# Expert feed-forward weight split: whole-chunk double buffering replaced by half-chunk units in four slots

A Trainium2 kernel in raw Bass, reviewed for correctness before it was run.

## The reference

~~~python
import math
import jax, jax.numpy as jnp
from jax import lax
import numpy as np
D_MODEL = 1024
BATCH = 1
SEQ = 128
DEPTH = 2
DEC_BATCH = 1
DEC_SEQ = 512
PAST_LEN = 128
GRID_W = 64
ROPE_BASE = 10000.0
EPS = 1e-6
Q_BLOCK = 128
DA_HEADS = 4
DA_DH = 64
DA_OUT = DA_HEADS * 2 * DA_DH
MLA_HEADS = 8
MLA_Q_RANK = 256
MLA_KV_RANK = 128
MLA_NOPE = 64
MLA_ROPE = 32
MLA_V = 64
MLA_OUT = MLA_HEADS * MLA_V
SWA_HEADS = 8
SWA_KV_HEADS = 2
SWA_DH = 64
WINDOW = 128
W_BLOCK = 128
SWA_OUT = SWA_HEADS * SWA_DH
IN_SIZES = (DA_OUT, DA_OUT, DA_OUT, MLA_Q_RANK, MLA_KV_RANK, MLA_ROPE,
            SWA_HEADS * SWA_DH, SWA_KV_HEADS * SWA_DH, SWA_KV_HEADS * SWA_DH)
IN_COLS = 3 * DA_OUT + MLA_Q_RANK + MLA_KV_RANK + MLA_ROPE + SWA_HEADS * SWA_DH + 2 * SWA_KV_HEADS * SWA_DH
N_EXPERTS = 16
EXPERT_FF = 1024
CAPACITY_FACTOR = 2
kernel_name = 'hybrid_flow_prefix_diffmla_swa_ec'
def rms_norm(x, g):
    xf = x.astype(jnp.float32)
    y = xf * lax.rsqrt(jnp.mean(xf * xf, axis=-1, keepdims=True) + EPS)
    return y.astype(x.dtype) * g
def axial_rope(n_tokens, rot_dim):
    rows = n_tokens // GRID_W
    row = jnp.repeat(jnp.arange(rows, dtype=jnp.float32), GRID_W)
    col = jnp.tile(jnp.arange(GRID_W, dtype=jnp.float32), rows)
    n_freq = rot_dim // 4
    inv = ROPE_BASE ** (-jnp.arange(n_freq, dtype=jnp.float32) / n_freq)
    ang = jnp.concatenate([row[:, None] * inv, col[:, None] * inv], axis=-1)
    return jnp.cos(ang), jnp.sin(ang)
def apply_rope(x, cs):
    cos, sin = cs
    xf = x.astype(jnp.float32).reshape(x.shape[:-1] + (x.shape[-1] // 2, 2))
    x1, x2 = xf[..., 0], xf[..., 1]
    c = cos[None, :, None, :]
    s = sin[None, :, None, :]
    out = jnp.stack([x1 * c - x2 * s, x1 * s + x2 * c], axis=-1).reshape(x.shape)
    return out.astype(x.dtype)
def _q_blocks(t):
    B, S = t.shape[0], t.shape[1]
    return t.reshape((B, S // Q_BLOCK, Q_BLOCK) + t.shape[2:]).swapaxes(0, 1)
def _unblock(o):
    o = o.swapaxes(0, 1)
    return o.reshape((o.shape[0], o.shape[1] * o.shape[2]) + o.shape[3:])
def softmax_attention(q, k, v, scale, sink=None):
    def one(qb):
        s = jnp.einsum('bqhd,bkhd->bhqk', qb, k).astype(jnp.float32) * scale
        if sink is None:
            p = jax.nn.softmax(s, axis=-1)
        else:
            sk = jnp.broadcast_to(sink.astype(jnp.float32)[None, :, None, None], s.shape[:-1] + (1,))
            p = jax.nn.softmax(jnp.concatenate([s, sk], axis=-1), axis=-1)[..., :-1]
        return jnp.einsum('bhqk,bkhd->bqhd', p.astype(v.dtype), v)
    return _unblock(lax.map(one, _q_blocks(q)))
def diff_attention(q1, q2, k1, k2, v, lam, scale):
    def one(qs):
        b1, b2 = qs
        a1 = jax.nn.softmax(jnp.einsum('bqhd,bkhd->bhqk', b1, k1).astype(jnp.float32) * scale, axis=-1)
        a2 = jax.nn.softmax(jnp.einsum('bqhd,bkhd->bhqk', b2, k2).astype(jnp.float32) * scale, axis=-1)
        return jnp.einsum('bhqk,bkhd->bqhd', (a1 - lam * a2).astype(v.dtype), v)
    return _unblock(lax.map(one, (_q_blocks(q1), _q_blocks(q2))))
def window_attention(q, k, v, ck, cv, sink, scale):
    B, N, Hq, dh = q.shape
    Hkv = k.shape[2]
    G = Hq // Hkv
    nb = N // W_BLOCK
    qb = q.reshape(B, nb, W_BLOCK, Hkv, G, dh)
    pad = ((0, 0), (W_BLOCK, W_BLOCK), (0, 0), (0, 0))
    kp, vp = jnp.pad(k, pad), jnp.pad(v, pad)
    idx = jnp.arange(nb)[:, None] * W_BLOCK + jnp.arange(3 * W_BLOCK)[None, :]
    kb, vb = kp[:, idx], vp[:, idx]
    qpos = jnp.arange(N).reshape(nb, W_BLOCK)
    kpos = idx - W_BLOCK
    valid = ((jnp.abs(qpos[:, :, None] - kpos[:, None, :]) <= WINDOW)
             & (kpos[:, None, :] >= 0) & (kpos[:, None, :] < N))
    s_loc = jnp.einsum('bnqhgd,bnjhd->bnhgqj', qb, kb).astype(jnp.float32) * scale
    s_loc = jnp.where(valid[None, :, None, None], s_loc, -jnp.inf)
    s_ctx = jnp.einsum('bnqhgd,bchd->bnhgqc', qb, ck).astype(jnp.float32) * scale
    s_sink = jnp.broadcast_to(sink.astype(jnp.float32).reshape(Hkv, G)[None, None, :, :, None, None],
                              s_loc.shape[:-1] + (1,))
    p = jax.nn.softmax(jnp.concatenate([s_loc, s_ctx, s_sink], axis=-1), axis=-1)
    n_loc = s_loc.shape[-1]
    p_loc = p[..., :n_loc].astype(v.dtype)
    p_ctx = p[..., n_loc:-1].astype(v.dtype)
    o = jnp.einsum('bnhgqj,bnjhd->bnqhgd', p_loc, vb) + jnp.einsum('bnhgqc,bchd->bnqhgd', p_ctx, cv)
    return o.reshape(B, N, Hq, dh)
def mixing_sublayer(h, p, layer, ctx, rope):
    B, S, D = h.shape
    latent = ctx is not None
    offs = np.cumsum(IN_SIZES)[:-1].tolist()
    da_q, da_k, da_v, m_q, m_kv, m_kr, s_q, s_k, s_v = jnp.split(h @ p['w_in'], offs, axis=-1)
    q = da_q.reshape(B, S, DA_HEADS, 2, DA_DH)
    q1, q2 = q[..., 0, :], q[..., 1, :]
    k_own = da_k.reshape(B, S, DA_HEADS, 2 * DA_DH)
    v_own = da_v.reshape(B, S, DA_HEADS, 2 * DA_DH)
    if latent:
        rope64, rope32 = rope
        q1, q2 = apply_rope(q1, rope64), apply_rope(q2, rope64)
        k_lat = jnp.concatenate([apply_rope(k_own[..., :DA_DH], rope64),
                                 apply_rope(k_own[..., DA_DH:], rope64)], axis=-1)
        k_all = jnp.concatenate([ctx[0], k_lat], axis=1)
        v_all = jnp.concatenate([ctx[1], v_own], axis=1)
    else:
        k_all, v_all = k_own, v_own
    lam_init = 0.8 - 0.6 * math.exp(-0.3 * layer)
    lam = (jnp.exp(jnp.sum((p['da_lq1'] * p['da_lk1']).astype(jnp.float32)))
           - jnp.exp(jnp.sum((p['da_lq2'] * p['da_lk2']).astype(jnp.float32))) + lam_init)
    o = diff_attention(q1, q2, k_all[..., :DA_DH], k_all[..., DA_DH:], v_all, lam, DA_DH ** -0.5)
    o_da = (rms_norm(o, p['da_subln']) * (1.0 - lam_init)).reshape(B, S, DA_OUT)
    cq = (rms_norm(m_q, p['mla_q_norm']) @ p['mla_w_qb']).reshape(B, S, MLA_HEADS, MLA_NOPE + MLA_ROPE)
    q_nope, q_rope = cq[..., :MLA_NOPE], cq[..., MLA_NOPE:]
    ckv_own = rms_norm(m_kv, p['mla_kv_norm'])
    kr_own = m_kr
    if latent:
        q_rope = apply_rope(q_rope, rope32)
        kr_lat = apply_rope(kr_own[:, :, None, :], rope32)[:, :, 0]
        ckv_all = jnp.concatenate([ctx[2], ckv_own], axis=1)
        kr_all = jnp.concatenate([ctx[3], kr_lat], axis=1)
    else:
        ckv_all, kr_all = ckv_own, kr_own
    Sk = ckv_all.shape[1]
    kv = (ckv_all @ p['mla_w_kvb']).reshape(B, Sk, MLA_HEADS, MLA_NOPE + MLA_V)
    k_m = jnp.concatenate([kv[..., :MLA_NOPE],
                           jnp.broadcast_to(kr_all[:, :, None, :], (B, Sk, MLA_HEADS, MLA_ROPE))], axis=-1)
    q_m = jnp.concatenate([q_nope, q_rope], axis=-1)
    o_mla = softmax_attention(q_m, k_m, kv[..., MLA_NOPE:], (MLA_NOPE + MLA_ROPE) ** -0.5).reshape(B, S, MLA_OUT)
    q_s = s_q.reshape(B, S, SWA_HEADS, SWA_DH)
    k_s = s_k.reshape(B, S, SWA_KV_HEADS, SWA_DH)
    v_s = s_v.reshape(B, S, SWA_KV_HEADS, SWA_DH)
    if latent:
        o = window_attention(apply_rope(q_s, rope64), apply_rope(k_s, rope64), v_s,
                             ctx[4], ctx[5], p['swa_sink'], SWA_DH ** -0.5)
    else:
        G = SWA_HEADS // SWA_KV_HEADS
        o = softmax_attention(q_s, jnp.repeat(k_s, G, axis=2), jnp.repeat(v_s, G, axis=2),
                              SWA_DH ** -0.5, p['swa_sink'])
    o_swa = o.reshape(B, S, SWA_OUT)
    g_da, g_mla, g_swa = jnp.split(jax.nn.sigmoid(h @ p['w_gate']), 3, axis=-1)
    merged = (g_da * (o_da @ p['w_br_da']) + g_mla * (o_mla @ p['w_br_mla'])
              + g_swa * (o_swa @ p['w_br_swa']))
    own = (k_own, v_own, ckv_own, kr_own, k_s, v_s)
    return merged @ p['w_o'], own
def expert_choice_ffn(h, w_router, w1, w3, w2):
    B, S, D = h.shape
    n_tok = B * S
    cap = CAPACITY_FACTOR * n_tok // N_EXPERTS
    xt = h.reshape(n_tok, D)
    aff = jax.nn.softmax((xt @ w_router).astype(jnp.float32), axis=-1)
    g, idx = lax.top_k(aff.T, cap)
    xe = xt[idx]
    hid = jax.nn.silu(jnp.einsum('ecd,edf->ecf', xe, w1)) * jnp.einsum('ecd,edf->ecf', xe, w3)
    ye = jnp.einsum('ecf,efd->ecd', hid, w2) * g[..., None].astype(h.dtype)
    out = jnp.zeros_like(xt).at[idx.reshape(-1)].add(ye.reshape(-1, D))
    return out.reshape(B, S, D)
def trunk_layer(x, mod, p, layer, ctx, rope):
    shift1, scale1, gate1, shift2, scale2, gate2 = jnp.split(mod, 6, axis=-1)
    h = rms_norm(x, p['norm1']) * (1.0 + scale1) + shift1
    mixed, own = mixing_sublayer(h, p, layer, ctx, rope)
    x = x + gate1 * mixed
    h = rms_norm(x, p['norm2']) * (1.0 + scale2) + shift2
    x = x + gate2 * expert_choice_ffn(h, p['w_router'], p['w_ff1'], p['w_ff3'], p['w_ff2'])
    return x, own
def setup_inputs(seed: int = 0) -> dict:
    key = jax.random.key(seed)
    ks = iter(jax.random.split(key, 48))
    def nrm(shape, scale):
        return jax.random.normal(next(ks), shape, jnp.float32) * scale
    def gain(shape):
        return 1.0 + nrm(shape, 0.05)
    D = D_MODEL
    return {
        'x_prompt': nrm((BATCH, SEQ, D), 1.0),
        'x_sample': nrm((DEC_BATCH, DEC_SEQ, D), 1.0),
        'cache_da_k': nrm((DEC_BATCH, DEPTH, PAST_LEN, DA_HEADS, 2 * DA_DH), 1.0),
        'cache_da_v': nrm((DEC_BATCH, DEPTH, PAST_LEN, DA_HEADS, 2 * DA_DH), 1.0),
        'cache_mla_ckv': nrm((DEC_BATCH, DEPTH, PAST_LEN, MLA_KV_RANK), 1.0),
        'cache_mla_krope': nrm((DEC_BATCH, DEPTH, PAST_LEN, MLA_ROPE), 1.0),
        'cache_swa_k': nrm((DEC_BATCH, DEPTH, PAST_LEN, SWA_KV_HEADS, SWA_DH), 1.0),
        'cache_swa_v': nrm((DEC_BATCH, DEPTH, PAST_LEN, SWA_KV_HEADS, SWA_DH), 1.0),
        'c': nrm((DEC_BATCH, D), 1.0),
        'c_ctx': nrm((D,), 1.0),
        'w_ada': nrm((DEPTH, D, 6 * D), 0.5 * D ** -0.5),
        'b_ada': nrm((DEPTH, 6 * D), 0.01),
        'norm1': gain((DEPTH, D)),
        'norm2': gain((DEPTH, D)),
        'w_in': nrm((DEPTH, D, IN_COLS), D ** -0.5),
        'da_lq1': nrm((DEPTH, DA_DH), 0.1),
        'da_lk1': nrm((DEPTH, DA_DH), 0.1),
        'da_lq2': nrm((DEPTH, DA_DH), 0.1),
        'da_lk2': nrm((DEPTH, DA_DH), 0.1),
        'da_subln': gain((DEPTH, 2 * DA_DH)),
        'mla_q_norm': gain((DEPTH, MLA_Q_RANK)),
        'mla_w_qb': nrm((DEPTH, MLA_Q_RANK, MLA_HEADS * (MLA_NOPE + MLA_ROPE)), MLA_Q_RANK ** -0.5),
        'mla_kv_norm': gain((DEPTH, MLA_KV_RANK)),
        'mla_w_kvb': nrm((DEPTH, MLA_KV_RANK, MLA_HEADS * (MLA_NOPE + MLA_V)), MLA_KV_RANK ** -0.5),
        'swa_sink': nrm((DEPTH, SWA_HEADS), 0.5),
        'w_gate': nrm((DEPTH, D, 3 * D), D ** -0.5),
        'w_br_da': nrm((DEPTH, DA_OUT, D), DA_OUT ** -0.5),
        'w_br_mla': nrm((DEPTH, MLA_OUT, D), MLA_OUT ** -0.5),
        'w_br_swa': nrm((DEPTH, SWA_OUT, D), SWA_OUT ** -0.5),
        'w_o': nrm((DEPTH, D, D), D ** -0.5),
        'w_router': nrm((DEPTH, D, N_EXPERTS), D ** -0.5),
        'w_ff1': nrm((DEPTH, N_EXPERTS, D, EXPERT_FF), D ** -0.5),
        'w_ff3': nrm((DEPTH, N_EXPERTS, D, EXPERT_FF), D ** -0.5),
        'w_ff2': nrm((DEPTH, N_EXPERTS, EXPERT_FF, D), EXPERT_FF ** -0.5),
        'final_norm': gain((D,)),
    }
def reference(x_prompt, x_sample, cache_da_k, cache_da_v, cache_mla_ckv, cache_mla_krope,
              cache_swa_k, cache_swa_v, c, c_ctx, w_ada, b_ada, norm1, norm2, w_in,
              da_lq1, da_lk1, da_lq2, da_lk2, da_subln, mla_q_norm, mla_w_qb, mla_kv_norm,
              mla_w_kvb, swa_sink, w_gate, w_br_da, w_br_mla, w_br_swa, w_o, w_router,
              w_ff1, w_ff3, w_ff2, final_norm):
    n_lat = x_sample.shape[1]
    rope = (axial_rope(n_lat, DA_DH), axial_rope(n_lat, MLA_ROPE))
    xp, xs = x_prompt, x_sample
    new = [[], [], [], [], [], []]
    for l in range(DEPTH):
        p = {'norm1': norm1[l], 'norm2': norm2[l], 'w_in': w_in[l],
             'da_lq1': da_lq1[l], 'da_lk1': da_lk1[l], 'da_lq2': da_lq2[l], 'da_lk2': da_lk2[l],
             'da_subln': da_subln[l], 'mla_q_norm': mla_q_norm[l], 'mla_w_qb': mla_w_qb[l],
             'mla_kv_norm': mla_kv_norm[l], 'mla_w_kvb': mla_w_kvb[l], 'swa_sink': swa_sink[l],
             'w_gate': w_gate[l], 'w_br_da': w_br_da[l], 'w_br_mla': w_br_mla[l],
             'w_br_swa': w_br_swa[l], 'w_o': w_o[l], 'w_router': w_router[l],
             'w_ff1': w_ff1[l], 'w_ff3': w_ff3[l], 'w_ff2': w_ff2[l]}
        mod_ctx = (jax.nn.silu(c_ctx) @ w_ada[l] + b_ada[l])[None, None, :]
        xp, own = trunk_layer(xp, mod_ctx, p, l, None, None)
        for i in range(6):
            new[i].append(own[i])
        mod_lat = (jax.nn.silu(c) @ w_ada[l] + b_ada[l])[:, None, :]
        ctx = (cache_da_k[:, l], cache_da_v[:, l], cache_mla_ckv[:, l], cache_mla_krope[:, l],
               cache_swa_k[:, l], cache_swa_v[:, l])
        xs, _ = trunk_layer(xs, mod_lat, p, l, ctx, rope)
    y_prompt = rms_norm(xp, final_norm)
    y_sample = rms_norm(xs, final_norm)
    return (y_prompt, y_sample, jnp.stack(new[0], axis=1), jnp.stack(new[1], axis=1),
            jnp.stack(new[2], axis=1), jnp.stack(new[3], axis=1), jnp.stack(new[4], axis=1),
            jnp.stack(new[5], axis=1))
_drawn_inputs = setup_inputs
def setup_inputs(seed=0):
    import zlib
    import numpy as np
    out = dict(_drawn_inputs(seed))
    spreads = {}
    factors = {'cache_mla_ckv': 6.365,
     'cache_mla_krope': 8.0,
     'cache_swa_k': 4.6,
     'cache_swa_v': 4.112,
     'b_ada': 3.718,
     'norm2': 3.752,
     'da_lq1': 7.302,
     'da_lk1': 8.0,
     'da_lq2': 7.545,
     'da_lk2': 6.676,
     'da_subln': 6.313,
     'mla_q_norm': 8.0,
     'swa_sink': 8.0}
    for name, (base, spread) in spreads.items():
        noise = np.random.default_rng([zlib.crc32(name.encode()), seed]).standard_normal(out[name].shape)
        drawn = base * np.exp(spread * noise) if base else spread * noise
        out[name] = __import__('jax').numpy.asarray(drawn.astype(out[name].dtype))
    for name, factor in factors.items():
        out[name] = (out[name] * factor).astype(out[name].dtype)
    return out
~~~

## The kernel before

This version passed the check below.

Parts that the change does not touch are left out, as marked.

~~~python
import math
from contextlib import ExitStack
import numpy as np
import concourse.bass as bass
from concourse import mybir
FP32 = mybir.dt.float32
FP32R = mybir.dt.float32r
ALU = mybir.AluOpType
ACT = mybir.ActivationFunctionType
AX = mybir.AxisListType
P = 128
D = 1024
KT = D // P
DEPTH = 2
NLAT, NPR, NCTX = 512, 128, 128
T = NLAT + NPR
TT = T // P
PRT = TT - 1
LT = NLAT // P
KEYS = NLAT + NCTX + NPR
KEY_TILES = KEYS // P
GRID_W = 64
ROPE_BASE = 10000.0
EPS = 1e-6
DA_H, DH = 4, 64
QR, KVR, MROPE, MNOPE, MV, MH = 256, 128, 32, 64, 64, 8
MQ = MNOPE + MROPE
SW_H, SW_KV = 8, 2
BR = 512
IN_COLS = 3 * BR + QR + KVR + MROPE + SW_H * DH + 2 * SW_KV * DH
MLA_AT = 3 * BR
SWQ_AT = MLA_AT + QR + KVR + MROPE
SWK_AT = SWQ_AT + SW_H * DH
SWV_AT = SWK_AT + SW_KV * DH
NE, FF = 16, 1024
CAP_L, CAP_P = 2 * NLAT // NE, 2 * NPR // NE
CAP = CAP_L + CAP_P
PAIRS = NE // 2
SLOTS_P = NE * CAP_P
NEG = -1.0e30
RING = 6
HALF = 4
CHUNK = HALF * 512
# ... lines 44 to 49 left out
CONST, CONST_COLS = _layout([
    ("ident", P), ("swap", P), ("swap32", MROPE), ("ones", P), ("mask_before", P), ("mask_after", P),
    ("iota", CAP_L), ("cos64", NLAT), ("sin64", NLAT), ("cos32", NLAT), ("sin32", NLAT)])
ROWS, NROWS = _layout([
# ... lines 54 to 112 left out
CHUNKS = layer_chunks()
FIRST = {}
for _i, _c in enumerate(CHUNKS):
    FIRST.setdefault(_c[0], _i)
N_DENSE = len(CHUNKS)
PAIR_CHUNKS = 2 * 12
LAYER_CHUNKS = N_DENSE + PAIRS * PAIR_CHUNKS
PAIR_SLOT = N_DENSE % RING
# ... lines 121 to 128 left out
DA_N, SW_N, MLA_N = TT * DA_H, TT * SW_H, TT * MH
PAIR_MM, PAIR_T, PAIR_O = 8, 5, 8
MM, _mm_dense = _turns([
    ("ada", 12), ("norm1", 1), ("da_q", 4), ("da_k", 4), ("da_rot", 8), ("da_v", TT), ("da_s", 2 * DA_N),
    ("da_out", 16), ("mla_in", 4), ("mla_norm", 2), ("kr_rot", 1), ("mla_v", KEY_TILES),
    ("mla_heads", MLA_N + 3 * MH), ("mla_out", 16), ("sw_q", 4), ("sw_k", 1), ("sw_rot", 5), ("sw_v", TT),
    ("sw_s", SW_N), ("sw_out", 16), ("o", 8), ("norm2", 1), ("router", 1), ("gather_p", 2),
    ("pairs", 0)])
MM["combine_p"] = _mm_dense + PAIRS * PAIR_MM
MM_LAYER = MM["combine_p"] + 1
MM_USES = [(MM_LAYER + 1) // 2, MM_LAYER // 2]
T_BEFORE = TT
TR, _t_dense = _turns([
    ("cols", 1), ("ada", 1), ("da_ctx", 1), ("da_new", 1), ("da", DA_N + TT), ("mla_ctx", 1), ("mla_new", 1),
    ("mla", MLA_N + TT), ("sw_ctx", 1), ("sw_new", 1), ("sw", SW_N + TT), ("h_tok", TT), ("aff", 1),
    ("pos", 1), ("hot_p", 1), ("pairs", 0)])
T_LAYER = _t_dense + PAIRS * PAIR_T
OO, _o_dense = _turns([("da", DA_N), ("mla", MLA_N), ("sw", SW_N), ("pairs", 0)])
O_LAYER = _o_dense + PAIRS * PAIR_O
O_USES = [O_LAYER // 2, O_LAYER // 2]
assert O_LAYER % 2 == 0 and _o_dense % 2 == 0
AF0, AF1, BF0, BF1, AO, BO = range(6)
USED_PAIR = PAIR_CHUNKS - 6
G0, G1 = 5, 6
def job_turn(q, last):
    return MM["pairs"] + 2 + (q if q < BO else (5 if last else 7))
def mla_s(i):
    h, t = divmod(i, TT)
    return MM["mla_heads"] + 3 + h * (TT + 3) + t + (3 if t >= 2 and h < MH - 1 else 0)
def mla_prep(h):
    return MM["mla_heads"] + (0 if h == 0 else 3 + (h - 1) * (TT + 3) + 2)
def t_order(n, per_tile, every):
    p, o, at = {}, {}, 0
    for s in range(n + 2):
        if 1 <= s <= n:
            p[s - 1] = at
            at += 1
        if every and s >= per_tile + 3 and (s - 3) % per_tile == 0:
            o[(s - 3) // per_tile - 1] = at
            at += 1
    for t in range(TT):
        if t not in o:
            o[t] = at
            at += 1
    return p, o
DA_TP, DA_TO = t_order(DA_N, DA_H, True)
SW_TP, SW_TO = t_order(SW_N, SW_H, True)
MLA_TP, MLA_TO = t_order(MLA_N, MH, False)
NEW_STORES = 4
SMALL_LOADS = 15
NM_LAYER = 2 * DA_N + MLA_N + SW_N
PER_LAYER = {
# ... lines 181 to 183 left out
def build(nc, a):
    ctx = ExitStack()
    with ctx:
        place = {}
        def sb(name, shape):
# ... lines 189 to 193 left out
            return t
        def rounded(name, host, at, shape):
            return nc.alloc_sbuf_tensor_at(name, shape, FP32R, offset=place[host] + 4 * at)
        ARENA = 53184
        arena_at = (nc.sbuf_base + 31) // 32 * 32
        ctx.enter_context(nc.sbuf_tensor("arena", [P, ARENA], FP32))
        place["end"] = 0
        def sem(name):
            return ctx.enter_context(nc.semaphore(name))
# ... lines 203 to 207 left out
        SCRATCH = 15872
# ... lines 209 to 243 left out
        ones = c_("ones")
        da_q, da_k = view(0, 4, T), view(2560, 4, KEYS)
        da_v = view(5632, KEY_TILES, 512)
        da_o = view(8704, 2, 512)
        da_p = [[view(9728 + (2 * i + m) * T, T) for m in range(2)] for i in range(2)]
        da_ctx = view(9728, 512)
        cq, ckv = view(0, 2, T), view(1280, KEYS)
        ml_v = view(2048, KEY_TILES, 512)
        ml_q = [view(5120 + i * T, T) for i in range(2)]
        ml_k = [view(6400 + i * KEYS, KEYS) for i in range(2)]
        ml_otok = view(7936, TT, 512)
        ml_p = [view(10496 + i * T, T) for i in range(2)]
        ml_o = view(2048, 4, T)
        sw_q, sw_kraw = view(0, 4, T), view(2560, KEYS)
        sw_k = view(3328, 2, KEYS)
        sw_v = view(4864, KEY_TILES, SW_KV * DH)
        sw_o = view(5632, 2, 512)
        sw_p = [view(6656 + i * 512, 512) for i in range(2)]
        ada_row = view(0, 6 * D)
        xe_p = view(0, KT, SLOTS_P)
        ye_ptok = view(0, 2, D)
        w_lo = [rounded(f"w_lo{i}", "scratch", 2048 + i * CHUNK, [P, HALF, 512]) for i in range(2)]
        w_hi = [rounded(f"w_hi{i}", "h", i * CHUNK, [P, HALF, 512]) for i in range(2)]
        x_hi = [rounded("xa_hi", "scratch", 6144, [P, KT, CAP]), rounded("xb_hi", "scratch", 7424, [P, KT, P])]
        x_lo = [rounded("xa_lo", "scratch", 6784, [P, KT, CAP]), rounded("xb_lo", "scratch", 8448, [P, KT, P])]
        hid = view(9472, FF)
        hid_hi = rounded("hid_hi", "h", 2 * CHUNK, [P, KT, P])
        hid_lo = rounded("hid_lo", "scratch", 10496, [P, KT, P])
        ye = view(11520, D)
        ye_pr = view(12544, D)
        hot = view(13568, LT, 2, CAP_L)
        hotw = view(14080, LT, 2, CAP_L)
        hotw_t = view(14592, NLAT)
        hot_p = view(15104, NE, CAP_P)
        hotw_p = view(15360, NE, CAP_P)
        hotw_pt = view(15616, 2, P)
        ROWS_OF = (CAP, P)
        LAT_OF = (slice(0, CAP_L), slice(P - CAP_L, P))
        PR_OF = (slice(CAP_L, CAP), slice(0, CAP_P))
        aff_e, work_e, mask_e = view(9472, T), view(10112, T), view(10752, T)
        cum_e = view(11392, T)
        ones_e, top8 = view(12032, T), view(12672, 8)
        mm = [ctx.enter_context(nc.psum_tensor(f"mm{i}", [P, 1024], FP32)) for i in range(2)]
        tp = ctx.enter_context(nc.psum_tensor("tp", [P, 1024], FP32))
        oo = [ctx.enter_context(nc.psum_tensor(f"oo{i}", [P, 512], FP32)) for i in range(2)]
# ... lines 289 to 331 left out
        def wait_mm_full(eng, l, j, e=None):
            eng.wait_ge(mm_full[j % 2], mm_count(l, j, e))
        def wait_mm_empty(eng, l, j, e=None):
            eng.wait_ge(mm_empty[j % 2], mm_count(l, j, e))
# ... lines 336 to 345 left out
        def wait_o_empty(eng, l, j, e=None):
            eng.wait_ge(o_empty[j % 2], o_count(l, j, e))
        def chunk_use(l, i, e=None):
            before = LAYER_CHUNKS // RING + (1 if i % RING < LAYER_CHUNKS % RING else 0)
            n = l * before + i // RING + 1
# ... lines 351 to 353 left out
        def _(sp):
# ... lines 355 to 373 left out
            with sp.Fori(0, DEPTH) as l:
# ... lines 375 to 387 left out
                def load(i):
                    kind, k0, c0, width = CHUNKS[i]
                    sp.wait_ge(chunks_free, l * LAYER_CHUNKS + (i + 1))
                    sp.dma_start(chunk_target(kind, i % RING, width),
                                 chunk_source(l, kind, k0, c0, width)).then_inc(slot_in[i % RING], 16)
                for i in range(FIRST["in"]):
                    load(i)
# ... lines 395 to 409 left out
                with sp.Fori(0, PAIRS) as e:
# ... lines 411 to 413 left out
                    for half, blocks in ((0, hidden), (1, hidden), (0, out), (1, out)):
                        for w, c0 in blocks:
                            for k0 in (0, HALF):
                                sp.wait_ge(chunks_free, l * LAYER_CHUNKS + e * PAIR_CHUNKS + (i + 1))
                                sp.dma_start(ring[i % RING][:, :, :],
                                             a[w][l, 2 * e + half, k0 * P:(k0 + HALF) * P, c0:c0 + 512]
                                             .rearrange("(k p) c -> p k c", p=P)).then_inc(slot_in[i % RING], 16)
                                i += 1
            sp.wait_ge(y_ready, 2)
# ... lines 423 to 428 left out
        def _(pool):
# ... lines 430 to 434 left out
            with pool.Fori(0, DEPTH) as l:
                def consumed(turn, n, e=None):
                    wait_mm_full(pool, l, turn, e)
                    pool.sem_inc(chunks_free, n)
                for b in range(12):
                    consumed(MM["ada"] + b, 2)
                consumed(MM["da_q"] + 3, 2)
                consumed(MM["da_k"] + 3, 2)
                consumed(MM["da_v"] + TT - 1, 2)
                consumed(MM["da_out"] + 7, 3)
                consumed(MM["da_out"] + 15, 3)
                consumed(MM["mla_in"] + 3, 2)
                consumed(mla_prep(MH - 1) + 2, 2)
                consumed(MM["mla_out"] + 7, 3)
                consumed(MM["mla_out"] + 15, 3)
                consumed(MM["sw_q"] + 3, 2)
                consumed(MM["sw_v"] + TT - 1, 2)
                consumed(MM["sw_out"] + 7, 3)
                consumed(MM["sw_out"] + 15, 3)
                consumed(MM["o"] + 3, 2)
                consumed(MM["o"] + 7, 2)
                with pool.Fori(0, PAIRS) as e:
                    for n in range(PAIR_CHUNKS):
                        pool.wait_ge(w_ready, (l * PAIRS + e) * PAIR_CHUNKS + (n + 1))
                        pool.sem_inc(chunks_free, 1)
        @block.tensor
        def _(pe):
            pe.wait_ge(const_in, 16)
            pe.wait_ge(x_in, 32)
            for t in range(TT):
                pe.wait_ge(t_empty, t + 1)
                for k in range(KT):
                    last = pe.transpose(tp[:, k * P:(k + 1) * P], tok[:, t, k * P:(k + 1) * P], ident)
                last.then_inc(t_full, 1)
            def product(out, lhs, rhs, terms):
                for n in range(terms):
                    for lo, hi in ((0, 512), (512, T)):
                        last = pe.matmul(out[:, lo:hi], lhs(n), rhs(n)[:, lo:hi],
                                         start=(n == 0), stop=(n == terms - 1))
                return last
            def norm_sum(l, turn, sq0, used0, tiles):
                wait_mm_empty(pe, l, turn)
                for k in range(tiles):
                    pe.wait_ge(sq_ready, l * PER_LAYER["sq_ready"] + (sq0 + k + 1))
                    for lo, hi in ((0, 512), (512, T)):
                        last = pe.matmul(mm[turn % 2][:, lo:hi], ones, tmp[k % 2][:, lo:hi],
                                         start=(k == 0), stop=(k == tiles - 1))
                    last.then_inc(sq_used if k < tiles - 1 else mm_full[turn % 2], 1)
            def wait_chunks(l, i, n, e=None):
                for c in range(i, i + n):
                    pe.wait_ge(slot_in[c % RING], 16 * chunk_use(l, c, e))
            def weight(i, k, c0, c1):
                return ring[(i + k // HALF) % RING][:, k % HALF, c0:c1]
            def branch_out(l, chunk, turn, o_t):
                for m in range(KT):
# ... lines 490 to 495 left out
                    product(mm[j % 2], lambda k: weight(c, k, m0, m0 + P), lambda k: h[:, k, :], KT)\
                        .then_inc(mm_full[j % 2], 1)
                    wait_mm_empty(pe, l, j + 1)
                    product(mm[(j + 1) % 2], lambda k: weight(c + 2, k, m0, m0 + P), lambda k: o_t[:, k, :], 4)\
                        .then_inc(mm_full[(j + 1) % 2], 1)
            def values(l, chunk, turn, c0, width):
                for t in range(TT):
                    j = turn + t
                    wait_mm_empty(pe, l, j)
                    for k in range(KT):
                        last = pe.matmul(mm[j % 2][:, 0:width], h[:, k, t * P:(t + 1) * P],
                                         weight(chunk, k, c0, c0 + width), start=(k == 0), stop=(k == KT - 1))
                    last.then_inc(mm_full[j % 2], 1)
            def attention(l, n, score, tiles, p_ready, probs, v_of, width, tr, t_p, o_base, after):
                for s in range(n + 2):
# ... lines 511 to 546 left out
            with pe.Fori(0, DEPTH) as l:
# ... lines 548 to 551 left out
                for b in range(12):
# ... lines 553 to 555 left out
                    for k in range(KT):
                        last = pe.matmul(mm[j % 2][0:2, 0:512], silu_c[:, k, :], weight(2 * b, k, 0, 512),
                                         start=(k == 0), stop=(k == KT - 1))
                    last.then_inc(mm_full[j % 2], 1)
                wait_mm_read(pe, l, MM["ada"] + 10)
                wait_mm_read(pe, l, MM["ada"] + 11)
# ... lines 562 to 574 left out
                for name, cc in (("da_q", c), ("da_k", c + 2)):
                    wait_chunks(l, cc, 2)
                    for m in range(4):
                        j = MM[name] + m
                        wait_mm_empty(pe, l, j)
                        product(mm[j % 2], lambda k: weight(cc, k, m * P, (m + 1) * P), lambda k: h[:, k, :], KT)\
                            .then_inc(mm_full[j % 2], 1)
                for m in range(8):
                    src = da_q[:, m, 0:NLAT] if m < 4 else da_k[:, m - 4, 0:NLAT]
                    j = MM["da_rot"] + m
                    wait_mm_read(pe, l, (MM["da_q"] if m < 4 else MM["da_k"] - 4) + m)
                    wait_mm_empty(pe, l, j)
                    pe.matmul(mm[j % 2][:, 0:NLAT], c_("swap"), src, start=True, stop=True).then_inc(mm_full[j % 2], 1)
                wait_chunks(l, c + 4, 2)
                values(l, c + 4, MM["da_v"], 0, 512)
# ... lines 590 to 598 left out
                def da_score(i):
                    t, hd = divmod(i, DA_H)
                    for m in range(2):
# ... lines 602 to 604 left out
                        for lo, hi, at in latent_keys(t):
                            last = pe.matmul(mm[j % 2][:, at:at + hi - lo], da_q[r, hd, t * P:(t + 1) * P],
                                             da_k[r, hd, lo:hi], start=True, stop=True)
                        last.then_inc(mm_full[j % 2], 1)
                def da_values(i, b):
                    t, hd = divmod(i, DA_H)
# ... lines 611 to 626 left out
                for m in range(4):
                    j = MM["mla_in"] + m
                    wait_mm_empty(pe, l, j)
                    if m < 3:
                        product(mm[j % 2], lambda k: weight(c, k, m * P, (m + 1) * P), lambda k: h[:, k, :], KT)\
                            .then_inc(mm_full[j % 2], 1)
                    else:
                        product(mm[j % 2][MNOPE:MQ, :], lambda k: weight(c, k, 3 * P, 3 * P + MROPE),
                                lambda k: h[:, k, :], KT).then_inc(mm_full[j % 2], 1)
                norm_sum(l, MM["mla_norm"], KT, KT - 1, 2)
                norm_sum(l, MM["mla_norm"] + 1, KT + 2, KT, 1)
# ... lines 638 to 641 left out
                pe.matmul(mm[j % 2][MNOPE:MQ, 0:NLAT], c_("swap32", slice(MNOPE, MQ)), ml_k[0][MNOPE:MQ, 0:NLAT],
                          start=True, stop=True).then_inc(mm_full[j % 2], 1)
                pe.wait_ge(c_normed, l * 2 + 2)
                wait_t_read(pe, l, TR["mla_ctx"])
# ... lines 646 to 655 left out
                def project_head(hd):
                    j = mla_prep(hd)
                    wait_mm_empty(pe, l, j)
                    product(mm[j % 2][0:MQ, :], lambda k: wqb[:, k, hd * MQ:(hd + 1) * MQ], lambda k: cq[:, k, :], 2)\
                        .then_inc(mm_full[j % 2], 1)
                    wait_mm_empty(pe, l, j + 1)
                    for lo, hi in ((0, 512), (512, KEYS)):
                        last = pe.matmul(mm[(j + 1) % 2][0:MNOPE, lo:hi], wkvb[:, hd, 0:MNOPE], ckv[:, lo:hi],
                                         start=True, stop=True)
                    last.then_inc(mm_full[(j + 1) % 2], 1)
                    wait_mm_read(pe, l, j)
                    wait_mm_empty(pe, l, j + 2)
                    pe.sem_inc(pe_waited, 1)
                    pe.matmul(mm[(j + 2) % 2][MNOPE:MQ, 0:NLAT], c_("swap32", slice(MNOPE, MQ)),
                              ml_q[hd % 2][MNOPE:MQ, 0:NLAT], start=True, stop=True)\
                        .then_inc(mm_full[(j + 2) % 2], 1)
                pe.wait_ge(kr_ready, l + 1)
                wait_t_empty(pe, l, TR["mla_new"])
# ... lines 674 to 679 left out
                def mla_score(i):
# ... lines 681 to 688 left out
                    for lo, hi, at in latent_keys(t):
                        last = pe.matmul(mm[j % 2][:, at:at + hi - lo], ml_q[hd % 2][0:MQ, t * P:(t + 1) * P],
                                         ml_k[hd % 2][0:MQ, lo:hi], start=True, stop=True)
                    last.then_inc(mm_full[j % 2], 1)
                attention(l, MLA_N, mla_score, lambda i: 5 if i % TT < LT else 1,
                          lambda i: wait_mm_read(pe, l, mla_s(i)), lambda i: ml_p[i % 2],
# ... lines 695 to 704 left out
                for m in range(4):
                    j = MM["sw_q"] + m
                    wait_mm_empty(pe, l, j)
                    product(mm[j % 2], lambda k: weight(c, k, m * P, (m + 1) * P), lambda k: h[:, k, :], KT)\
                        .then_inc(mm_full[j % 2], 1)
                wait_chunks(l, c + 2, 2)
                j = MM["sw_k"]
                wait_mm_empty(pe, l, j)
                product(mm[j % 2], lambda k: weight(c + 2, k, 0, P), lambda k: h[:, k, :], KT).then_inc(mm_full[j % 2], 1)
                for m in range(5):
                    src = sw_q[:, m, 0:NLAT] if m < 4 else sw_kraw[:, 0:NLAT]
                    j = MM["sw_rot"] + m
                    wait_mm_read(pe, l, MM["sw_q"] + m)
                    wait_mm_empty(pe, l, j)
                    pe.matmul(mm[j % 2][:, 0:NLAT], c_("swap"), src, start=True, stop=True).then_inc(mm_full[j % 2], 1)
                values(l, c + 2, MM["sw_v"], P, SW_KV * DH)
                wait_t_empty(pe, l, TR["sw_new"])
# ... lines 722 to 726 left out
                def sw_score(i):
# ... lines 728 to 736 left out
                    else:
# ... lines 738 to 744 left out
                        last = pe.matmul(out[:, n:n + P], q, sw_k[r, g, NLAT:T], start=True, stop=True)
                    last.then_inc(mm_full[j % 2], 1)
                def sw_values(i, b):
                    t, hd = divmod(i, SW_H)
# ... lines 749 to 767 left out
                for m in range(KT):
# ... lines 769 to 773 left out
                    product(mm[j % 2], lambda k: weight(c, k, (m % 4) * P, (m % 4 + 1) * P),
                            lambda k: merged[:, k, :], KT).then_inc(mm_full[j % 2], 1)
                norm_sum(l, MM["norm2"], KT + 3, KT, KT)
                pe.wait_ge(h_ready, l * 2 + 2)
# ... lines 778 to 780 left out
                for t in range(TT):
                    for k in range(KT):
                        last = pe.matmul(mm[j % 2][:, t * NE:(t + 1) * NE], h[:, k, t * P:(t + 1) * P], wr[:, k, :],
                                         start=(k == 0), stop=(k == KT - 1))
                last.then_inc(mm_full[j % 2], 1)
                for t in range(TT):
                    wait_t_empty(pe, l, TR["h_tok"] + t)
# ... lines 788 to 803 left out
                for g in range(2):
                    j = MM["gather_p"] + g
                    wait_mm_empty(pe, l, j)
                    for k in range(4):
                        last = pe.matmul(mm[j % 2][:, k * SLOTS_P:(k + 1) * SLOTS_P],
                                         tok[:, PRT, (4 * g + k) * P:(4 * g + k + 1) * P],
                                         hot_p.rearrange("p e s -> p (e s)"), start=True, stop=True)
                    last.then_inc(mm_full[j % 2], 1)
                wait_t_empty(pe, l, TR["hot_p"])
                for g in range(2):
# ... lines 814 to 816 left out
                def gather(turn, g, e, of):
                    if g == 0:
                        pe.wait_ge(hot_ready, l * PAIRS + of + 1)
                    wait_mm_empty(pe, l, turn, e)
                    for k in range(4):
                        for t in range(LT):
                            last = pe.matmul(mm[turn % 2][:, k * P:(k + 1) * P],
                                             tok[:, t, (4 * g + k) * P:(4 * g + k + 1) * P],
                                             hot[:, t, :, :].rearrange("p a s -> p (a s)"),
                                             start=(t == 0), stop=(t == LT - 1))
                    last.then_inc(mm_full[turn % 2], 1)
                def turn_hot(turn, e, of):
                    pe.wait_ge(hotw_ready, l * PAIRS + of + 1)
                    wait_t_empty(pe, l, turn, e)
                    for t in range(LT):
                        last = pe.transpose(tp[:, t * P:(t + 1) * P], hotw[:, t, :, :].rearrange("p a s -> p (a s)"),
                                            ident)
                    last.then_inc(t_full, 1)
                def job(q, e, last_pair):
                    half = q % 2 if q >= AO else q // 2
                    rows_ = ROWS_OF[half]
                    hi, lo = (hid_hi, hid_lo) if q >= AO else (x_hi[half], x_lo[half])
                    j = job_turn(q, last_pair)
                    out = mm[j % 2]
                    wait_mm_empty(pe, l, j, e)
                    for c in range(4):
                        n = 4 * q + c
                        pe.wait_ge(w_ready, (l * PAIRS + e) * PAIR_CHUNKS + (n + 1))
                        bank = (c // 2) * 512
                        for kk in range(HALF):
                            k = (c % 2) * HALF + kk
                            for i, (a_, b_) in enumerate(((hi, w_lo), (lo, w_hi), (hi, w_hi))):
                                last = pe.matmul(out[0:rows_, bank:bank + 512], a_[:, k, 0:rows_],
                                                 b_[n % 2][:, kk, :], start=(k == 0 and i == 0),
                                                 stop=(k == KT - 1 and i == 2))
                        last.then_inc(mm_full[j % 2] if c == 3 else w_used, 1)
                def turn_hidden(q, turn, e):
                    half, n = q // 2, q % 2
                    rows_ = ROWS_OF[half]
                    pe.wait_ge(hid_ready, (l * PAIRS + e) * 4 + (q + 1))
                    wait_t_empty(pe, l, turn, e)
                    for k in range(4):
                        last = pe.transpose(tp[:, k * P:k * P + rows_],
                                            hid[0:rows_, (4 * n + k) * P:(4 * n + k + 1) * P],
                                            ident[0:rows_, 0:rows_])
                    last.then_inc(t_full, 1)
                def pair(e, last_pair=False):
                    m0, t0 = MM["pairs"] + 2, TR["pairs"] + 1
                    pe.wait_ge(xe_ready, l * PAIRS + e + 1)
                    job(AF0, e, last_pair)
                    job(AF1, e, last_pair)
                    turn_hidden(AF0, t0, e)
                    job(BF0, e, last_pair)
                    turn_hidden(AF1, t0 + 1, e)
                    job(BF1, e, last_pair)
                    wait_t_read(pe, l, t0 + 1, e)
                    job(AO, e, last_pair)
# ... lines 874 to 880 left out
                    job(BO, e, last_pair)
                    pe.wait_ge(ye_done, l * PAIRS + e + 1)
                    if last_pair:
                        wait_t_read(pe, l, TR["pairs"] + 5, e - 1)
# ... lines 885 to 902 left out
                for k in range(KT):
                    for g in range(2):
                        last = pe.matmul(mm[j % 2][:, k * P:(k + 1) * P], ye_ptok[:, g, k * P:(k + 1) * P],
                                         hotw_pt[:, g, :], start=(g == 0), stop=(g == 1))
                last.then_inc(mm_full[j % 2], 1)
            norm_sum(DEPTH, 0, 0, 0, KT)
            pe.wait_ge(h_ready, DEPTH * 2 + 1)
# ... lines 910 to 915 left out
        def _(act):
# ... lines 917 to 946 left out
            with act.Fori(0, DEPTH) as l:
# ... lines 948 to 1121 left out
                wait_t_full(act, l, TR["sw"] + SW_TO[PRT])
                copy(sw_q[:, :, PRT * P:T], tp[:, 0:512].rearrange("p (m t) -> p m t", m=4)).then_inc(t_empty, 1)
                gates(l, MM["sw_out"])
                act.wait_ge(new_sent, l * NEW_STORES * 16 + NEW_STORES * 16)
                act.wait_ge(x_ready, l * 2 + 2)
                squares(l, KT, KT + 3, KT, lambda k: x[:, k, :])
                first_rstd(l, 3)
                shifts(l, 1, 24)
                act.wait_ge(lg_ready, l + 1)
                act.activation(aff[:, :, :], aff[:, :, :], ACT.Exp).then_inc(lg_e, 1)
                for t in range(TT):
                    wait_t_full(act, l, TR["h_tok"] + t)
                    copy(tok[:, t, :], tp[:, :]).then_inc(t_empty, 1)
                for g in range(2):
                    j = MM["gather_p"] + g
                    wait_mm_full(act, l, j)
                    copy(xe_p[:, 4 * g:4 * g + 4, :],
                         mm[j % 2][:, :].rearrange("p (k s) -> p k s", k=4)).then_inc(mm_empty[j % 2], 1)
                wait_t_full(act, l, TR["hot_p"])
                copy(hotw_pt.rearrange("p g s -> p (g s)"), tp[:, 0:2 * P]).then_inc(t_empty, 1)
                def hi_of_chunk(n, e, last_pair=False):
                    if n >= 2:
                        if (n - 2) % 4 == 3:
                            wait_mm_full(act, l, job_turn((n - 2) // 4, last_pair), e)
                        else:
                            act.wait_ge(w_used, (l * PAIRS + e) * USED_PAIR + ((n - 2) - (n - 2) // 4 + 2))
                    i = N_DENSE + n
                    act.wait_ge(slot_in[i % RING], 16 * chunk_use(l, i, e))
                    copy(w_hi[n % 2][:, :, :], ring[i % RING][:, :, :]).then_inc(w_hi_ready, 1)
                def hi_of_tokens(turn, g, e):
                    wait_mm_full(act, l, turn, e)
                    v = mm[turn % 2][:, 0:512].rearrange("p (k s) -> p k s", k=4)
                    copy(x_hi[0][:, 4 * g:4 * g + 4, LAT_OF[0]], v[:, :, 0:CAP_L])
                    copy(x_hi[1][:, 4 * g:4 * g + 4, LAT_OF[1]], v[:, :, CAP_L:]).then_inc(xhi_ready, 1)
                def hi_of_prompt(of):
                    for half in range(2):
                        last = copy(x_hi[half][:, :, PR_OF[half]],
                                    xe_p[:, :, bass.ds(CAP_P * (2 * of + half), CAP_P)])
                    last.then_inc(xhi_ready, 1)
                def silu(q, e, last_pair):
                    j = job_turn(q, last_pair)
                    rows_ = ROWS_OF[q // 2]
                    wait_mm_full(act, l, j, e)
                    act.activation(tmp[q % 2][0:rows_, 0:512], mm[j % 2][0:rows_, 0:512], ACT.Silu)\
                        .then_inc(silu_out, 1)
                def hi_of_hidden(q, turn, e):
                    rows_ = ROWS_OF[q // 2]
                    n = q % 2
                    wait_t_full(act, l, turn, e)
                    copy(hid_hi[:, 4 * n:4 * n + 4, 0:rows_],
                         tp[:, 0:512].rearrange("p (k s) -> p k s", k=4)[:, :, 0:rows_]).then_inc(hid_hi_ready, 1)
                def outputs(q, e, last_pair):
# ... lines 1174 to 1176 left out
                    if half == 0:
                        act.wait_ge(ye_stored, 32 * (l * PAIRS + e) + 32)
                    copy(ye_pr[PR_OF[half], :], mm[j % 2][PR_OF[half], :])
                    copy(ye[LAT_OF[half], :], mm[j % 2][LAT_OF[half], :]).then_inc(mm_empty[j % 2], 1)
# ... lines 1181 to 1223 left out
                pair(PAIRS - 1, True)
                act.wait_ge(ye_stored, 32 * PAIRS * l + (32 * PAIRS + 32))
                act.dma_start(ye_ptok, a["ye_pr"].rearrange("e s c -> (e s) c").rearrange("(g p) c -> p g c", p=P))\
                    .then_inc(ye_back, 16)
# ... lines 1228 to 1236 left out
        def _(dve):
# ... lines 1238 to 1305 left out
            with dve.Fori(0, DEPTH) as l:
# ... lines 1307 to 1538 left out
                   pos_t[:, PRT, :].unsqueeze(2).to_broadcast([P, NE, CAP_P]), ALU.is_equal)
                dve.drain()
                tt(hotw_p, hot_p, aff[:, PRT, :].unsqueeze(2).to_broadcast([P, NE, CAP_P]), ALU.mult)\
                    .then_inc(hotp_ready, 1)
                for v in (x_hi[1], x_lo[1]):
                    dve.memset(v[:, :, CAP_P:P - CAP_L].bitcast(FP32), 0.0)
                def f(v):
                    return v.bitcast(FP32)
                def select(of):
                    for half in range(2):
                        last = tt(hot[:, :, half, :], c_("iota").unsqueeze(1).to_broadcast([P, LT, CAP_L]),
                                  pos_t[:, 0:LT, bass.ds(2 * of + half, 1)].to_broadcast([P, LT, CAP_L]),
                                  ALU.is_equal)
                    last.then_inc(hot_ready, 1)
                def weigh(of):
                    for half in range(2):
                        last = tt(hotw[:, :, half, :], hot[:, :, half, :],
                                  aff[:, 0:LT, bass.ds(2 * of + half, 1)].to_broadcast([P, LT, CAP_L]), ALU.mult)
                    last.then_inc(hotw_ready, 1)
                def lo_of_chunk(n, e):
                    i = N_DENSE + n
                    dve.wait_ge(w_hi_ready, (l * PAIRS + e) * PAIR_CHUNKS + (n + 1))
                    tt(w_lo[n % 2][:, :, :], ring[i % RING][:, :, :], f(w_hi[n % 2][:, :, :]), ALU.subtract)\
                        .then_inc(w_ready, 1)
                def lo_of_tokens(turn, g, e, of):
                    dve.wait_ge(xhi_ready, (l * PAIRS + of) * 3 + (g + 1))
                    v = mm[turn % 2][:, 0:512].rearrange("p (k s) -> p k s", k=4)
                    for half in range(2):
                        cs = LAT_OF[half]
                        last = tt(x_lo[half][:, 4 * g:4 * g + 4, cs], v[:, :, half * CAP_L:(half + 1) * CAP_L],
                                  f(x_hi[half][:, 4 * g:4 * g + 4, cs]), ALU.subtract)
                    last.then_inc(mm_empty[turn % 2], 1)
                def lo_of_prompt(of):
                    dve.wait_ge(xhi_ready, (l * PAIRS + of) * 3 + 3)
                    for half in range(2):
                        cs = PR_OF[half]
                        last = tt(x_lo[half][:, :, cs], xe_p[:, :, bass.ds(CAP_P * (2 * of + half), CAP_P)],
                                  f(x_hi[half][:, :, cs]), ALU.subtract)
                    dve.drain()
                    dve.sem_inc(xe_ready, 1)
                def hidden(q, e, last_pair):
                    j = job_turn(q, last_pair)
                    rows_ = ROWS_OF[q // 2]
                    n = q % 2
                    dve.wait_ge(silu_out, (l * PAIRS + e) * 4 + (q + 1))
                    tt(hid[0:rows_, n * 512:(n + 1) * 512], mm[j % 2][0:rows_, 512:1024], tmp[n][0:rows_, 0:512],
                       ALU.mult).then_inc(mm_empty[j % 2], 1)
                    dve.drain()
                    dve.sem_inc(hid_ready, 1)
                def lo_of_hidden(q, e):
                    rows_ = ROWS_OF[q // 2]
                    n = q % 2
                    dve.wait_ge(hid_hi_ready, (l * PAIRS + e) * 4 + (q + 1))
                    tt(hid_lo[:, 4 * n:4 * n + 4, 0:rows_],
                       tp[:, 0:512].rearrange("p (k s) -> p k s", k=4)[:, :, 0:rows_],
                       f(hid_hi[:, 4 * n:4 * n + 4, 0:rows_]), ALU.subtract).then_inc(t_empty, 1)
                def pair(e, last_pair=False):
                    m0, t0 = MM["pairs"] + 2, TR["pairs"] + 1
# ... lines 1597 to 1650 left out
_INS = ["x_prompt", "x_sample", "cache_da_k", "cache_da_v", "cache_mla_ckv", "cache_mla_krope",
# ... lines 1652 to 1655 left out
_OUTS = [("y_prompt", (1, NPR, D)), ("y_sample", (1, NLAT, D)),
# ... lines 1657 to 1659 left out
def kernel(**inputs):
# ... lines 1661 to 1665 left out
    for name, value in [(n, inputs[n]) for n in _INS] + [("const", table), ("lam", lam)]:
        v = np.ascontiguousarray(value)
        arrays[f"in_{name}"] = v
        a[name] = nc.dram_tensor(f"in_{name}", v.shape, mybir.dt.from_np(v.dtype), kind="ExternalInput").ap()
    for name, shape in _OUTS:
        a[name] = nc.dram_tensor(f"out_{name}", shape, FP32, kind="ExternalOutput").ap()
    a["ye_pr"] = nc.dram_tensor("ye_pr_rows", (NE, CAP_P, D), FP32, kind="Internal").ap()
# ... lines 1673 to 1676 left out
~~~

## The change

The expert matmuls use a rounded high part and a residual low part of each streamed weight chunk, made by the scalar and vector engines and consumed by the tensor engine. This version cuts every 4-row-tile chunk into two units and gives the high and low parts four half-size slots each, in the same SBUF bytes as before. The split of one half can then overlap the matmuls on the other, and a slot goes back to the scalar engine after half a chunk. The DMA ring stays at whole chunks, and the semaphore counts for the split pipeline are rescaled to units.

~~~diff
--- before.py
+++ after.py
@@ -147,9 +147,14 @@
 O_LAYER = _o_dense + PAIRS * PAIR_O
 O_USES = [O_LAYER // 2, O_LAYER // 2]
 assert O_LAYER % 2 == 0 and _o_dense % 2 == 0
 AF0, AF1, BF0, BF1, AO, BO = range(6)
-USED_PAIR = PAIR_CHUNKS - 6
+UNITS = 2
+SPLITS = 4
+UK = HALF // UNITS
+PAIR_UNITS = PAIR_CHUNKS * UNITS
+JOB_UNITS = 4 * UNITS
+USED_PAIR = PAIR_UNITS - 6
 G0, G1 = 5, 6
 def job_turn(q, last):
     return MM["pairs"] + 2 + (q if q < BO else (5 if last else 7))
 def mla_s(i):
@@ -261,10 +266,10 @@
         sw_p = [view(6656 + i * 512, 512) for i in range(2)]
         ada_row = view(0, 6 * D)
         xe_p = view(0, KT, SLOTS_P)
         ye_ptok = view(0, 2, D)
-        w_lo = [rounded(f"w_lo{i}", "scratch", 2048 + i * CHUNK, [P, HALF, 512]) for i in range(2)]
-        w_hi = [rounded(f"w_hi{i}", "h", i * CHUNK, [P, HALF, 512]) for i in range(2)]
+        w_lo = [rounded(f"w_lo{i}", "scratch", 2048 + i * UK * 512, [P, UK, 512]) for i in range(SPLITS)]
+        w_hi = [rounded(f"w_hi{i}", "h", i * UK * 512, [P, UK, 512]) for i in range(SPLITS)]
         x_hi = [rounded("xa_hi", "scratch", 6144, [P, KT, CAP]), rounded("xb_hi", "scratch", 7424, [P, KT, P])]
         x_lo = [rounded("xa_lo", "scratch", 6784, [P, KT, CAP]), rounded("xb_lo", "scratch", 8448, [P, KT, P])]
         hid = view(9472, FF)
         hid_hi = rounded("hid_hi", "h", 2 * CHUNK, [P, KT, P])
@@ -454,9 +459,9 @@
                 consumed(MM["o"] + 3, 2)
                 consumed(MM["o"] + 7, 2)
                 with pool.Fori(0, PAIRS) as e:
                     for n in range(PAIR_CHUNKS):
-                        pool.wait_ge(w_ready, (l * PAIRS + e) * PAIR_CHUNKS + (n + 1))
+                        pool.wait_ge(w_ready, (l * PAIRS + e) * PAIR_UNITS + (n + 1) * UNITS)
                         pool.sem_inc(chunks_free, 1)
         @block.tensor
         def _(pe):
             pe.wait_ge(const_in, 16)
@@ -838,19 +843,19 @@
                     hi, lo = (hid_hi, hid_lo) if q >= AO else (x_hi[half], x_lo[half])
                     j = job_turn(q, last_pair)
                     out = mm[j % 2]
                     wait_mm_empty(pe, l, j, e)
-                    for c in range(4):
-                        n = 4 * q + c
-                        pe.wait_ge(w_ready, (l * PAIRS + e) * PAIR_CHUNKS + (n + 1))
-                        bank = (c // 2) * 512
-                        for kk in range(HALF):
-                            k = (c % 2) * HALF + kk
+                    for c in range(JOB_UNITS):
+                        n = JOB_UNITS * q + c
+                        pe.wait_ge(w_ready, (l * PAIRS + e) * PAIR_UNITS + (n + 1))
+                        bank = (c // (2 * UNITS)) * 512
+                        for kk in range(UK):
+                            k = (c % (2 * UNITS)) * UK + kk
                             for i, (a_, b_) in enumerate(((hi, w_lo), (lo, w_hi), (hi, w_hi))):
                                 last = pe.matmul(out[0:rows_, bank:bank + 512], a_[:, k, 0:rows_],
-                                                 b_[n % 2][:, kk, :], start=(k == 0 and i == 0),
+                                                 b_[n % SPLITS][:, kk, :], start=(k == 0 and i == 0),
                                                  stop=(k == KT - 1 and i == 2))
-                        last.then_inc(mm_full[j % 2] if c == 3 else w_used, 1)
+                        last.then_inc(mm_full[j % 2] if c == JOB_UNITS - 1 else w_used, 1)
                 def turn_hidden(q, turn, e):
                     half, n = q // 2, q % 2
                     rows_ = ROWS_OF[half]
                     pe.wait_ge(hid_ready, (l * PAIRS + e) * 4 + (q + 1))
@@ -1139,16 +1144,21 @@
                          mm[j % 2][:, :].rearrange("p (k s) -> p k s", k=4)).then_inc(mm_empty[j % 2], 1)
                 wait_t_full(act, l, TR["hot_p"])
                 copy(hotw_pt.rearrange("p g s -> p (g s)"), tp[:, 0:2 * P]).then_inc(t_empty, 1)
                 def hi_of_chunk(n, e, last_pair=False):
-                    if n >= 2:
-                        if (n - 2) % 4 == 3:
-                            wait_mm_full(act, l, job_turn((n - 2) // 4, last_pair), e)
-                        else:
-                            act.wait_ge(w_used, (l * PAIRS + e) * USED_PAIR + ((n - 2) - (n - 2) // 4 + 2))
                     i = N_DENSE + n
-                    act.wait_ge(slot_in[i % RING], 16 * chunk_use(l, i, e))
-                    copy(w_hi[n % 2][:, :, :], ring[i % RING][:, :, :]).then_inc(w_hi_ready, 1)
+                    for u in range(UNITS):
+                        m = UNITS * n + u
+                        p = m - SPLITS
+                        if p >= 0:
+                            if p % JOB_UNITS == JOB_UNITS - 1:
+                                wait_mm_full(act, l, job_turn(p // JOB_UNITS, last_pair), e)
+                            else:
+                                act.wait_ge(w_used, (l * PAIRS + e) * USED_PAIR + (p - p // JOB_UNITS + 2))
+                        if u == 0:
+                            act.wait_ge(slot_in[i % RING], 16 * chunk_use(l, i, e))
+                        copy(w_hi[m % SPLITS][:, :, :], ring[i % RING][:, u * UK:(u + 1) * UK, :])\
+                            .then_inc(w_hi_ready, 1)
                 def hi_of_tokens(turn, g, e):
                     wait_mm_full(act, l, turn, e)
                     v = mm[turn % 2][:, 0:512].rearrange("p (k s) -> p k s", k=4)
                     copy(x_hi[0][:, 4 * g:4 * g + 4, LAT_OF[0]], v[:, :, 0:CAP_L])
@@ -1556,11 +1566,13 @@
                                   aff[:, 0:LT, bass.ds(2 * of + half, 1)].to_broadcast([P, LT, CAP_L]), ALU.mult)
                     last.then_inc(hotw_ready, 1)
                 def lo_of_chunk(n, e):
                     i = N_DENSE + n
-                    dve.wait_ge(w_hi_ready, (l * PAIRS + e) * PAIR_CHUNKS + (n + 1))
-                    tt(w_lo[n % 2][:, :, :], ring[i % RING][:, :, :], f(w_hi[n % 2][:, :, :]), ALU.subtract)\
-                        .then_inc(w_ready, 1)
+                    for u in range(UNITS):
+                        m = UNITS * n + u
+                        dve.wait_ge(w_hi_ready, (l * PAIRS + e) * PAIR_UNITS + (m + 1))
+                        tt(w_lo[m % SPLITS][:, :, :], ring[i % RING][:, u * UK:(u + 1) * UK, :],
+                           f(w_hi[m % SPLITS][:, :, :]), ALU.subtract).then_inc(w_ready, 1)
                 def lo_of_tokens(turn, g, e, of):
                     dve.wait_ge(xhi_ready, (l * PAIRS + of) * 3 + (g + 1))
                     v = mm[turn % 2][:, 0:512].rearrange("p (k s) -> p k s", k=4)
                     for half in range(2):
~~~

## The check

The check is the build for the chip, then a run in the instruction-level simulator with its race detector on. The run must end, and the outputs must be finite and agree with the reference within bounds. The ways it can end:

A. it passes
B. a data race: two accesses to the same memory (SBUF, PSUM or DRAM) that nothing orders, a PSUM bank conflict among them
C. a semaphore race: a wait that different increments can meet, or an increment or clear that is not ordered with a wait and can change what the wait sees
D. deadlock or hang: instructions wait on each other for ever, whether the build finds the cycle, the simulator stops, or the run times out
E. NaN or inf turns up in an output or on the way
F. wrong values: finite, but they differ from the reference by more than the check allows
G. a read of memory that was never written or still holds another tile's data, or an access out of bounds
H. the build refuses the kernel: no space, an operand or instruction that the hardware rules do not allow, or a check of the builder such as low-precision accumulation
I. the chip stops the program with an error

## The review, before the run

**Slot memory.** `w_lo` starts at scratch 2048 with `UK * 512` = 1024 columns per slot. Four slots end at 6144, where `xa_hi` begins. `w_hi` covers h 0 to 4096, and `hid_hi` starts at `2 * CHUNK` = 4096. Old slot i is exactly new slots 2i and 2i+1, so chunk n still owns the same bytes. The overlaps with `h` and scratch do not change.

**Indices.** With `JOB_UNITS` = 8, units c = 0..3 go to bank 0 and c = 4..7 to column 512. The row tile `k = (c % 4) * 2 + kk` runs 0..7 in each bank. The splitters take `ring[...][:, u * UK:(u + 1) * UK, :]` for m = 2n+u, and PE reads slot `n % SPLITS` with the same numbering. Loads arrive as k0 = 0 then 4 for each block, which matches. `start` fires once per bank at k = 0 and `stop` at k = 7. The three products keep their accumulation order, so the numerics do not move.

**w_hi_ready and w_ready.** ACT and DVE each increment once per unit, 48 per pair, and every base shown is `PAIR_UNITS` = 48. PE waits for n+1 with n = 8q+c. The pool waits for `(n + 1) * UNITS` before freeing a ring chunk, so both halves have been read by DVE and, through `w_hi_ready`, by ACT. `chunks_free` still rises by one per chunk, so `chunk_use` and the SP waits hold.

**w_used.** Each job increments it for c = 0..6 and raises `mm_full` at c = 7. That is 6 × 7 = 42 per pair, equal to `USED_PAIR` = 48 − 6. ACT waits for `p - p // JOB_UNITS + 2`. After unit p the in-pair count is p − p//8 + 1, so the formula needs an initial credit of one. The old formula needed that same credit: for old chunk 4 it waits for 4 when only chunks 0, 1 and 2 have incremented, which would hang without a credit. That version passed.

Sample values with the credit:
- p = 0 waits for 2, and unit 0 gives 2.
- p = 6 waits for 8, and seven units give 8.
- p = 7 uses `mm_full`.
- p = 8 waits for 9, and eight increments give 9.
- p = 43 waits for 40, and 35 + 4 + 1 = 40.

**Slot reuse.** ACT rewrites `w_hi[m % 4]` after PE has consumed unit m−4. PE had waited for `w_ready` of that unit, which DVE raised after reading the same `w_hi` slot. DVE rewrites `w_lo[m % 4]` after `w_hi_ready`, which follows ACT's wait. All four slots close transitively.

**Pair boundary.** The calls of `hi_of_chunk` with n = 0 and 1, units 0..3, carry no consumption wait. They write the slots that units 44..47, which are old chunks 22 and 23, also use. The old code also left its calls with n = 0 and 1 unguarded in the same bytes at the same program position. The order, from code not shown, therefore still serves.

**Deadlock.** hi_of_chunk(n) needs the two halves of chunk n−2, DVE needs the halves of n, and PE needs the halves of n. Contracting units into chunks gives the old dependency graph, so no new cycle appears. On leaving each helper, an engine knows as much as before, so ordering that other buffers borrowed from these waits survives.

**Ring read.** Only u = 0 waits on `slot_in`. The u = 1 copy follows in the same ACT queue, and one DMA fills the whole chunk.

**Build.** The new tensor names are distinct. Slots are 4096 bytes apart. Dtypes and matmul widths do not change. The largest new count is 2 × 8 × 48 = 768, below the 1344 that `slot_in` already reaches (252 chunks per layer, 42 per slot, 2 layers, 16 each).

**Least trusted place.** The ACT and DVE `pair` bodies are not shown. A leftover wait there on `w_ready`, `w_hi_ready` or `w_used` in chunk units would be stale. Every visible use was rescaled, and those bodies are built from the helpers shown.

Chances: A 0.90, B 0.03, C 0.015, D 0.025, E 0.003, F 0.012, G 0.003, H 0.01, I 0.002.

Forecast: A.

## The result

The version passed the check.

## Which parts matter

Each of these was run through the same check:

- the change without its part at lines 842 to 852 (from `for c in range(4):`) of the kernel before: was refused by the build ("IndexError: index 2 for dimension 1 is out of range [0, 2) for [128, 2, 512]. Note bass does not support negative indexing. /   line 465, in build: @block.tensor /   line 903, in _: pair(e)")
- the change without its part at lines 1143 to 1150 (from `if n >= 2:`) of the kernel before: was refused by the build ("AssertionError: activation free size mismatch: AP[0] has 1024 elements per partition, AP[1] has 2048 elements per partition /   line 920, in build: @block.scalar /   line 1220, in _: hi_of_chunk(0, 0)")
- the change without its part at lines 1560 to 1562 (from `dve.wait_ge(w_hi_ready, (l * PAIRS + e) * PAIR_CHUNKS + (n + 1))`) of the kernel before: was refused by the build ("AssertionError: tensor_tensor free size mismatch: AP[0] has 1024 elements per partition, AP[1] has 2048 elements per partition /   line 1246, in build: @block.vector /   line 1640, in _: lo_of_chunk(0, 0)")

## Why

**The bytes do not move.** `w_lo` slot i now starts at scratch `2048 + i * UK * 512`, with `UK` = 2. Four slots of 1024 columns fill 2048 to 6144, and `xa_hi` starts at 6144. The `w_hi` slots fill `h` from 0 to 4096, and `hid_hi` starts at `2 * CHUNK` = 4096. Units 2n and 2n+1 use slots 2(n mod 2) and 2(n mod 2)+1, which are the old slot of chunk n.

**The matmuls do not move either.** In `job`, `k = (c % (2 * UNITS)) * UK + kk` runs 0 to 7 within each half of `out`. `start` and `stop` therefore fire once per bank, and the three products keep their order. A wrong modulus here that kept `k` below 8 would have paired weight rows with the wrong `a_[:, k, ...]`, a fault that no operand shape would show (not run).

**The reuse wait is the riskiest line.** ACT may rewrite the slot of unit m only after PE has finished unit p = m − 4. Each job raises `w_used` for c = 0 to 6 and `mm_full` for c = 7. After a unit p that is not the last of its job, the pair has p + 1 − p//8 increments, and ACT waits for `p - p // JOB_UNITS + 2`. The old formula had the same extra one: for chunk 4 it asked for 4 when chunks 0 to 2 had given 3. Since the old version passed, an initial increment must exist in the lines left out.

Per pair the total is 6 × 7 = 42, which is `PAIR_UNITS - 6`. Had `USED_PAIR` stayed at 18, the second pair would have begun with waits near 20 against a count already near 43. Those waits would have passed at once, and ACT could have overwritten slots that PE still read (not run).

**The rest of the chain follows by transitivity.**
- PE waits on `w_ready` for each unit.
- DVE raises `w_ready` after reading the ring and `w_hi`, behind its wait on `w_hi_ready`.
- DVE rewrites `w_lo` only after ACT's increment, which from unit 4 of a pair on stands behind the reuse wait.

**Ring slots are still freed whole.** Pool waits for `(n + 1) * UNITS` before `pool.sem_inc(chunks_free, 1)`. With the old wait, chunk 1 of the first pair would have been freed after two units, which are both of chunk 0. SP could then have loaded over data not yet split (not run). One DMA fills a chunk, so the single `slot_in` wait at u = 0 covers the second copy in the same ACT queue.

**No new cycle.** Unit m needs unit m − 4, which is the same half of chunk n − 2. Merging the halves gives back the old dependency graph, and that version finished.

**What the runs decide.** Both whole versions passed. The three runs with a part left out were all refused by the build, over an index or a free-size mismatch. They show that PE, ACT and DVE must change together with the slot shape. They do not test any semaphore count.

Three parts were not left out in any run: `USED_PAIR`, the slot allocation and pool's wait. The order at the pair boundary and the initial `w_used` increment both rest on lines left out. What supports them is that the old code made the same demands there and passed.

## On a chip

The pass does not show whether the finer split is faster: ACT and DVE now issue twice as many split instructions, and the Trainium skill's page "VectorE: DVE Perf Modes" says both engines pay a fixed extra latency per SBUF-source instruction, best spread over 512 or more elements; each unit has 1024. That page also ties one hang to two SBUF inputs that start in different quadrants; by the code, the ring and `w_hi` operands of the split both start at partition 0. How the chip rounds the FP32R copies is settled by nothing shown.

## The review in hindsight

The forecast was right. The deciding step was counting `w_used` exactly: 42 increments per pair against `USED_PAIR`, with the values at p = 0, 6, 7, 8 and 43. The review did not take the `+ 2` for an off-by-one. It showed that the old formula needed the same initial increment, and used the old version's pass to close the point. Seeing that two new slots are exactly one old slot carried the other half, because it reduced the pair boundary and the aliases with `h` and scratch to questions already answered.

One sentence went slightly beyond the text: "those bodies are built from the helpers shown" was stated about code the review itself called not shown. The build messages later name `hi_of_chunk(0, 0)` and `lo_of_chunk(0, 0)`, called from the engine blocks themselves, and PE's `pair(e)`; they do not show what the ACT and DVE `pair` bodies contain. The review listed those bodies as its least trusted place.

## What to carry to other kernels

When a pipeline's unit of work is made smaller, recount every semaphore in the new unit: the increments per trip, the base for each outer trip, and any consumer that still works in the old unit, as the pool engine does here with `(n + 1) * UNITS`. Then check whether the new slots tile the old ones exactly and each unit waits for the same half of the same earlier chunk; where they do, the old version's order is what to compare the new waits with, one by one. The build's shape checks caught each half-made edit of the loops tried here, but they say nothing about the counts, so those must be worked out by hand.
